# A change to a kernel

A Trainium2 kernel in Tile for eight cores. Each change is traced through the code before it is run; then its result is given, and at the end why.

## The inputs

From the reference program:

~~~python
D_MODEL = 1024
BATCH = 1
SEQ = 1024
DEPTH = 1
RET_HEADS = 4
RET_DK = 128
RET_DV = 256
RET_CHUNK = 128
SWA_HEADS = 8
SWA_KV_HEADS = 2
SWA_DH = 64
WINDOW = 128
D_FF = 4 * D_MODEL
EPS = 1e-6
RET_QK = RET_HEADS * RET_DK
RET_V = RET_HEADS * RET_DV
SWA_Q = SWA_HEADS * SWA_DH
SWA_KV = SWA_KV_HEADS * SWA_DH
IN_SPLITS = (RET_QK, RET_QK, RET_V, RET_V, SWA_Q, SWA_KV, SWA_KV, D_MODEL, D_MODEL)
D_IN = sum(IN_SPLITS)
SPLIT_IDX = tuple(int(i) for i in np.cumsum(IN_SPLITS)[:-1])
MIX_WIDTH = D_MODEL
POOL_WIDTH = MIX_WIDTH // 2
POOL_WINDOWS = (2, 4, 8, 16)
N_POOL_GROUPS = len(POOL_WINDOWS)
POOL_GROUP_WIDTH = POOL_WIDTH // N_POOL_GROUPS
ATTN_WIDTH = MIX_WIDTH - POOL_WIDTH
HEAD_DIM = 64
N_HEADS = ATTN_WIDTH // HEAD_DIM
IN_WIDTH = POOL_WIDTH + 3 * ATTN_WIDTH + N_HEADS
D_FF_2 = 4 * D_MODEL
BLOCK_Q = 128
LN_EPS = 1e-5
NEG_INF = -1e30
ALPHA = float((2.0 * DEPTH) ** 0.25)
BETA = float((8.0 * DEPTH) ** -0.25)
_drawn_inputs = setup_float32
def setup_float32(seed=0):
    out = dict(first_inputs(seed))
    for name, value in second_inputs(seed + 1).items():
        if name != "x":
            out[name + "_2"] = value
    return out
def setup_float32(seed=0):
    import zlib
    import numpy as np
    out = dict(_drawn_inputs(seed))
    spreads = {}
    factors = {'post_mix_norm': 3.557,
     'pre_mlp_norm': 4.133,
     'post_mlp_norm': 4.521,
     'b_f_2': 4.328,
     'pool_scale_2': 3.191,
     'ln2_b_2': 2.667}
    for name, (base, spread) in spreads.items():
        noise = np.random.default_rng([zlib.crc32(name.encode()), seed]).standard_normal(out[name].shape)
        drawn = base * np.exp(spread * noise) if base else spread * noise
        out[name] = __import__('jax').numpy.asarray(drawn.astype(out[name].dtype))
    for name, factor in factors.items():
        out[name] = (out[name] * factor).astype(out[name].dtype)
    return out
def setup_inputs():
    return {k: jnp.asarray(v).astype(jnp.bfloat16) for k, v in setup_float32(0).items()}
~~~

## The kernel

This version passes the check below. Parts that the changes do not touch are left out, as marked.

~~~python
import numpy as np
import ml_dtypes
from concourse import mybir
import concourse.bass as bass
from concourse.libnrt import CoreAddress
from concourse.replica_groups import get_dma_mask_from_physical, logical_to_physical_core_id
BF = mybir.dt.bfloat16
F32 = mybir.dt.float32
AF = mybir.ActivationFunctionType
ALU = mybir.AluOpType
AX = mybir.AxisListType
G8 = [list(range(8))]
EPS = 1e-6
LN_EPS = 1e-5
ALPHA = float(2.0 ** 0.25)
NEG = -1e30
WINS = (2, 4, 8, 16)
def input_shard_spec():
    ax = ("core_a", "core_b", "hbm")
    return {
        "w_up": (None, None, ax),
        "w_down": (None, ax, None),
        "w_mlp1_2": (None, None, ax),
        "w_mlp2_2": (None, ax, None),
        "sinks": (None, ax),
    }
def _tables():
    bf = ml_dtypes.bfloat16
    i = np.arange(128)
    ident = np.eye(128, dtype=np.float32)
    mqk = np.where(i[None, :] > i[:, None], NEG, 0.0).astype(np.float32)
    mkq = np.ascontiguousarray(mqk.T)
    common = np.concatenate([ident, mqk, mkq], axis=1).astype(bf)
    tri = (i[:, None] <= i[None, :]).astype(np.float32)
    ones = np.ones((128, 128), np.float32)
    fcommon = np.concatenate([tri, ones], axis=1)
    percore_f = np.zeros((8, 128, 131), np.float32)
    percore_b = np.zeros((8, 128, 512 + 1024), np.float32)
    k = np.arange(256)
# ... lines 40 to 65 left out
def kernel(tc, ins, outs):
    nc = tc.nc
    out = outs[0]
    common, fcommon, percore_f, percore_b = _tables()
    t_common = nc.inline_tensor(common, name="t_common")
    t_fcommon = nc.inline_tensor(fcommon, name="t_fcommon")
    t_pf = nc.inline_tensor(percore_f.reshape(8 * 128, 131), name="t_pf")
    t_pb = nc.inline_tensor(percore_b.reshape(8 * 128, 1536), name="t_pb")
    V, S, P, T = nc.vector, nc.scalar, nc.gpsimd, nc.tensor
    sp = nc.sync
    with tc.sbuf_pool(name="sb", bufs=1) as sb, tc.psum_pool(name="pa", bufs=2) as pa, tc.psum_pool(name="pb", bufs=4) as pb, tc.manual_schedule(engines={mybir.EngineType.PE, mybir.EngineType.DVE, mybir.EngineType.Activation}):
        def psA(name, shape=(128, 1024), dt=F32):
            return pa.tile(list(shape), dt, tag="A", name=name)
        def psB(name, shape=(128, 512), dt=F32):
            return pb.tile(list(shape), dt, tag="B", name=name)
        def st(name, shape, dt=BF, tag=None):
            return sb.tile(list(shape), dt, name=name, tag=tag or name)
        def dep(later, earlier, sync=True):
            tc.add_manual_dep(later.ins, earlier.ins.name, mybir.DependencyInfo(
                mybir.DependencyClass.Sync if sync else mybir.DependencyClass.NoSync, mybir.DependencyReason.DATA), reason="order")
        def load(dst, src, after=None, eng=None):
            d = (eng or sp).dma_start(out=dst, in_=src)
            if after is not None:
                dep(d, after)
            return d
        def table_set(name):
            S.preload_act_table_set(name)
        def bvec(name, src, n=1024, eng=None, tag=None, after=None):
            t = st("bv_" + name, [128, n], tag=tag)
            load(t[:], src.partition_broadcast(128), after, eng)
            return t
        def rsqrt(o, i, scale, epst):
            S.activation(out=o, in_=i, func=AF.Ln, scale=scale, bias=epst)
            S.activation(out=o, in_=o, func=AF.Exp, scale=-0.5)
        def allgather(name, mine, tag):
            ev = [st(f"{name}{j}", [128, 8] + list(m.shape[1:]), tag=f"{tag}{j}") for j, m in enumerate(mine)]
            with tc.collective(replica_groups=G8, shared_outs=[e[:] for e in ev], sems=len(ev)) as cc:
                for j, (e, m) in enumerate(zip(ev, mine)):
                    n = cc.remote_dma_broadcast_einops(e[:], m[:], remote_sem=cc.sems[j], repeat="R p k t -> S p R k t")
                    cc.wait_inc(cc.sems[j], n, acquire=[e[:]])
            return ev
        def alltoall(name, srcs, dsts):
            with tc.collective(replica_groups=G8, shared_outs=[d[:] for d in dsts], sems=len(dsts)) as cc:
                for j, (s_, d) in enumerate(zip(srcs, dsts)):
                    n = cc.remote_dma_broadcast_einops(d[:], s_[:], remote_sem=cc.sems[j], rearrange="R p S f -> S p R f")
                    cc.wait_inc(cc.sems[j], n, acquire=[d[:]])
        def tpiece(name, j, src, tag, big=False, eng=None):
            p = (psA if big else psB)(f"{name}_ps{j}", (128, 2, 128), BF)
            t = st(f"{name}{j}", [128, 2, 128], tag=f"{tag}{j}")
            for kk in range(2):
                T.transpose(out=p[:, kk, :], in_=src[:, kk * 128:(kk + 1) * 128], identity=ident)
            return t, (V.tensor_copy(out=t[:], in_=p[:]) if eng is V else S.copy(out=t[:], in_=p[:]))
        def tpieces(name, src, n, tag=None):
            return [tpiece(name, j, src[:, j * 256:(j + 1) * 256], tag or name)[0] for j in range(n)]
        wcount = [0]
        def warmup(n):
            wcount[0] += 1
            w_ = psA(f"warm{wcount[0]}")
            for _ in range(n):
                T.matmul(w_[:, 0:512], onesb[:], wrm[:], start=True, stop=True)
        Q4 = [slice(q * 256, (q + 1) * 256) for q in range(4)]
# ... lines 127 to 133 left out
        onesb = st("onesb", [128, 128])
# ... lines 135 to 144 left out
        def xk(k):
            return xT[k // 2][:, k % 2, :]
        def xblk(k, r):
            return xT[k // 2][:, k % 2, r * 128:(r + 1) * 128]
        def wslice(dst, off, n, o, after=None):
            load(dst[:, :, o:o + n], w_in[:, :, bass.ds(off, n)], after)
        def xload(k):
            return sp.dma_start_transpose(out=xr[k // 2][:, k % 2, :], in_=ins["x"][0][:, k * 128:(k + 1) * 128])
        gcol = st("gcol", [128, 8])
        S.dma_start(out=gcol[:], in_=ins["pre_mix_norm"][0].rearrange("(k p) -> p k", p=128))
        cm = st("cm", [128, 384])
        S.dma_start(out=cm[:], in_=t_common[:])
        ident, mqk, mkq = cm[:, 0:128], cm[:, 128:256], cm[:, 256:384]
# ... lines 158 to 169 left out
            m0 = xload(k)
        pf = st("pf", [128, 131], F32)
        pbt = st("pbt", [128, 1536])
        fc = st("fc", [128, 256], F32)
        sinkb = st("sinkb", [128, 1])
        sink = st("sink", [128, 1], F32)
        wslice(wv, pid * 128 + 1024, 128, 0)
# ... lines 177 to 191 left out
        x0 = st("x0", [128, 1024])
# ... lines 193 to 195 left out
        gpost = bvec("gpost", ins["post_mix_norm"][0])
        gpo = bvec("gpo", ins["post_mlp_norm"][0])
        bfv = bvec("bfv", ins["b_f_2"][0], 8)
        load(fc[:], t_fcommon[:])
        gpmc = st("gpmc", [128, 8])
        load(gpmc[:], ins["pre_mlp_norm"][0].rearrange("(k p) -> p k", p=128))
        warmup(12)
        gcf = st("gcf", [128, 8], F32)
        V.tensor_copy(out=gcf[:], in_=gcol[:])
# ... lines 205 to 214 left out
        def prj_mm(k, b):
            for h in range(2):
                o_ = prj[b][:, h * 512:(h + 1) * 512] if b < 2 else prs[h][:]
                T.matmul(o_, wq[:, k, b * 128:(b + 1) * 128], xk(k)[:, h * 512:(h + 1) * 512], start=(k == 0), stop=(k == 7))
        for k, b in [(0, 0), (1, 0), (0, 1), (1, 1), (2, 0), (2, 1), (3, 0), (3, 1), (0, 2), (1, 2), (2, 2), (3, 2)] + [(k, b) for k in range(4, 7) for b in (2, 0, 1)] + [(7, 2), (7, 0)]:
            prj_mm(k, b)
        V.tensor_copy(out=sink[:], in_=sinkb[:])
# ... lines 222 to 231 left out
        qks = st("qks", [128, 1024])
        ksT = st("ksT", [64, 1024])
        qsT = qks[0:64]
        def qks_ev(h):
            hs = slice(h * 512, (h + 1) * 512)
            V.tensor_tensor(out=qks[:, hs], in0=prs[h][:], in1=R0B[:, hs], op=ALU.mult)
            V.tensor_scalar(out=ksT[:, hs], in0=qks[64:128, hs], scalar1=0.125, scalar2=None, op0=ALU.mult)
        qks_ev(0)
        V.tensor_copy(out=kT[:], in_=prj[1][:])
        qks_ev(1)
        vt = st("vt", [128, 8, 128])
# ... lines 243 to 248 left out
        def pv_mm(r2):
            p = psB(f"pv{r2}", (128, 2, 256))
            if r2 == 0:
                for r in range(8):
                    T.matmul(p[:, 0, 192 + r:193 + r], acc[:, r * 128:(r + 1) * 128], onesb[:, 0:1], start=True, stop=True)
            for rr in range(2):
                for k in range(8):
                    T.matmul(p[:, rr, 0:192], xblk(k, 2 * r2 + rr), wv[:, k, :], start=(k == 0), stop=(k == 7))
            return p
        def vt_ev(p, r2):
            V.tensor_tensor(out=vt[:, 2 * r2:2 * r2 + 2, :], in0=p[:, :, 0:128], in1=r0q[:, 2 * r2:2 * r2 + 2].unsqueeze(2).broadcast_to([128, 2, 128]), op=ALU.mult)
        def vst_ev(p, r2):
            for rr in range(2):
                S.activation(out=vst[:, 2 * r2 + rr, 0:64], in_=p[:, rr, 128:192], func=AF.Copy, scale=r0t[:, 2 * r2 + rr:2 * r2 + rr + 1])
        S.copy(out=qT[:], in_=prj[0][:])
        pv0 = pv_mm(0)
        S.activation(out=r0q[:], in_=pv0[:, 0, 192:200], func=AF.Ln, scale=1.0 / 1024, bias=eps6[:])
        S.activation(out=r0t[:], in_=r0q[:], func=AF.Exp, scale=-0.5)
        S.activation(out=r0q[:], in_=r0q[:], func=AF.Exp, scale=-1.0)
# ... lines 268 to 291 left out
        def sw_exp(i2):
            for ii in range(4):
                i = i2 * 4 + ii
                S.activation(out=psw[:, i, :], in_=sw[i2][:, ii, :], func=AF.Exp, bias=nm[:, i:i + 1])
        sw_exp(0)
        ptile = st("ptile", [128, 8, 128])
# ... lines 298 to 303 left out
        kdec = st("kdec", [128, 8, 128])
# ... lines 305 to 307 left out
        S.activation(out=kdec[:], in_=pk[:], func=AF.Copy, scale=pf[:, 128:129])
        sw_exp(1)
        S.activation(out=es[:], in_=nm[:], func=AF.Exp, bias=sink[:])
        ss = st("ss", [128, 1], F32)
        S.activation(out=st("jk0", [128, 1024], tag="junk")[:], in_=x0[:], func=AF.Square, accum_out=ss[:])
# ... lines 313 to 321 left out
        def scan(lo, hi):
            for n in range(lo, hi):
                if n == 0:
                    V.tensor_copy(out=stf[:, 0, :], in_=kv[:, 0, :])
                else:
                    V.scalar_tensor_tensor(out=stf[:, n, :], in0=stf[:, n - 1, :], scalar=pf[:, 130:131], in1=kv[:, n, :], op0=ALU.mult, op1=ALU.add)
        pswT = st("pswT", [128, 8, 2, 128], tag="pt0")
        def sw_t(i4):
            pt = psB(f"pt{i4}", (128, 4, 2, 128), BF)
            for ii in range(4):
                for j in range(2):
                    T.transpose(out=pt[:, ii, j, :], in_=psw[:, i4 * 4 + ii, j * 128:(j + 1) * 128], identity=ident)
            if i4 == 0:
                V.tensor_copy(out=pswT[:, 0:4], in_=pt[:])
            else:
                S.copy(out=pswT[:, 4:8], in_=pt[:])
# ... lines 338 to 340 left out
        V.tensor_copy(out=stb[:], in_=stf[:])
        sw_t(1)
        sg_s = st("sg_s", [128, 8, 128])
        def g_part(r2):
            p = psB(f"pg{r2}", (128, 2, 128))
            for rr in range(2):
                for k in range(8):
                    T.matmul(p[:, rr, :], xblk(k, 2 * r2 + rr), wg[:, k, 0:128], start=(k == 0), stop=(k == 7))
            t = st(f"th{r2}", [128, 2, 128], tag=f"th{r2 % 2}")
            for rr in range(2):
                S.activation(out=t[:, rr, :], in_=p[:, rr, :], func=AF.Tanh, scale=r0h[:, 2 * r2 + rr:2 * r2 + rr + 1])
            V.scalar_tensor_tensor(out=sg_s[:, 2 * r2:2 * r2 + 2, :], in0=t[:], scalar=1.0, in1=p[:], op0=ALU.add, op1=ALU.mult)
# ... lines 353 to 359 left out
        V.tensor_tensor(out=den[:], in0=pvs[:, :, 64], in1=es[:], op=ALU.add)
        V.reciprocal(out=den[:], in_=den[:])
        sw_s = st("sw_s", [128, 8, 64])
        V.tensor_tensor(out=sw_s[:], in0=pvs[:, :, 0:64], in1=den[:].unsqueeze(2).broadcast_to([128, 8, 64]), op=ALU.mult)
# ... lines 364 to 369 left out
        o_s = st("o_s", [128, 8, 128])
        V.tensor_tensor(out=o_s[:], in0=po[:], in1=r0o[:].unsqueeze(2).broadcast_to([128, 8, 128]), op=ALU.mult)
# ... lines 372 to 383 left out
        def gt_part(r2):
            p = psB(f"pgt{r2}", (128, 2, 256))
            for rr in range(2):
                for k in range(8):
                    T.matmul(p[:, rr, :], xblk(k, 2 * r2 + rr), wg[:, k, 128:384], start=(k == 0), stop=(k == 7))
            for rr in range(2):
                S.activation(out=gt_s[:, 2 * r2 + rr, :], in_=p[:, rr, :], func=AF.Tanh, scale=r0h[:, 2 * r2 + rr:2 * r2 + rr + 1])
# ... lines 391 to 397 left out
        V.tensor_scalar(out=rst[:], in0=rst[:], scalar1=r0[:], scalar2=None, op0=ALU.mult)
        table_set("exp_and_others")
        gt_part(1)
        on = st("on", [128, 1024], tag="xrow")
# ... lines 402 to 414 left out
        V.tensor_copy(out=gpmf[:], in_=gpmc[:])
        def rms_bias(name, spt, c=None):
            b_ = st(name + "b", [128, 1], F32)
            V.tensor_tensor(out=b_[:], in0=spt[0][:], in1=spt[1][:], op=ALU.add)
            V.tensor_tensor(out=b_[:], in0=b_[:], in1=spt[2][:], op=ALU.add)
            V.tensor_scalar(out=b_[:], in0=b_[:], scalar1=1.0 / 1024 if c is None else c, scalar2=EPS, op0=ALU.mult, op1=ALU.add)
            return b_
        def rms_factor(name, spt, b_, c=None):
            l_ = st(name + "l", [128, 1], F32)
            S.activation(out=l_[:], in_=spt[3][:], func=AF.Ln, scale=1.0 / 1024 if c is None else c, bias=b_[:])
            return l_
        wup1 = st("wup1", [128, 8, 512])
# ... lines 427 to 431 left out
        wdn1 = st("wdn1", [128, 4, 1024])
# ... lines 433 to 442 left out
        V.tensor_scalar(out=sgf[:, 0:1024], in0=gtf[:, 0:1024], scalar1=0.5, scalar2=0.5, op0=ALU.mult, op1=ALU.add)
# ... lines 444 to 461 left out
        yg = st("yg", [128, 1024], F32, tag="f4")
# ... lines 463 to 471 left out
        S.activation(out=r1[:], in_=r1[:], func=AF.Exp, scale=-0.5)
        x1b = st("x1b", [128, 1024], tag="xrow2")
        warmup(6)
        x1T = []
        for q in range(4):
            V.scalar_tensor_tensor(out=x1b[:, Q4[q]], in0=yg[:, Q4[q]], scalar=r1[:], in1=x0[:, Q4[q]], op0=ALU.mult, op1=ALU.add)
            x1T.append(tpiece("x1T", q, x1b[:, Q4[q]], "mT")[0])
        warmup(6)
        x1 = st("x1", [128, 1024], F32, tag="xres0")
        V.scalar_tensor_tensor(out=x1[:], in0=yg[:], scalar=r1[:], in1=x0[:], op0=ALU.mult, op1=ALU.add)
        def mlp_up(name, xTm_, wup, ubias):
            xg_ = allgather(name + "x", xTm_, "xT")
            uT = st(name + "uT", [128, 4, 1024], tag="uT")
            for h in range(2):
                if h == 0:
                    pu = [psB(f"{name}u{f}")[:] for f in range(4)]
                else:
                    pa2 = [psA(f"{name}u{h}{a}", (128, 2, 512)) for a in range(2)]
                    pu = [pa2[f // 2][:, f % 2, :] for f in range(4)]
                for k in range(8):
                    for f in range(4):
                        mk = T.matmul(pu[f], wup[:, k, f * 128:(f + 1) * 128], xg_[k // 2][:, h * 4:(h + 1) * 4, k % 2, :], start=(k == 0), stop=(k == 7))
                if h == 0:
                    mark = mk
                for f in range(4):
                    rl = st(f"{name}rl{h}{f}", [128, 512], tag=f"rl{f}")
                    if ubias is None:
                        S.activation(out=rl[:], in_=pu[f], func=AF.Relu)
                    else:
                        S.activation(out=rl[:], in_=pu[f], func=AF.Relu, bias=ubias[:, f:f + 1])
                    V.tensor_tensor(out=uT[:, f, h * 512:(h + 1) * 512], in0=rl[:], in1=rl[:], op=ALU.mult)
            return uT, mark
        def mlp_down(name, uT, wdn, each):
            part = [st(f"{name}pt{c}", [128, 8, 256], tag=f"pt{c}") for c in range(4)]
            recv = [st(f"{name}rv{c}", [128, 8, 256], tag=f"xT{c}") for c in range(4)]
            for c in range(4):
                for s2 in range(4):
                    p = psB(f"{name}d{c}{s2}", (128, 2, 256))
                    for s in range(2):
                        so = (s2 * 2 + s) * 128
                        for f in range(4):
                            T.matmul(p[:, s, :], uT[:, f, so:so + 128], wdn[:, f, Q4[c]], start=(f == 0), stop=(f == 3))
                    if s2 % 2 == 0:
                        V.tensor_copy(out=part[c][:, s2 * 2:s2 * 2 + 2, :], in_=p[:])
                    else:
                        S.copy(out=part[c][:, s2 * 2:s2 * 2 + 2, :], in_=p[:])
            alltoall(name + "rs", part, recv)
            for c in range(4):
                v = psB(f"{name}v{c}", (128, 256))
                for r in range(8):
                    T.matmul(v[:], ident, recv[c][:, r, :], start=(r == 0), stop=(r == 7))
                each(c, v[:])
        uT1, mC = mlp_up("ma", x1T, wup1, None)
        w2 = ins["w_in_2"][0].rearrange("(k p) n -> p k n", p=128)
        w2a = st("w2a", [128, 8, 1024], tag="r2a")
        w2b = st("w2b", [128, 8, 520], tag="r2b")
        w2c = st("w2c", [128, 8, 512], tag="r2c")
# ... lines 529 to 543 left out
        S.activation(out=st("jk2", [128, 1024], tag="junk")[:], in_=x1[:], func=AF.Square, accum_out=ss2[:])
        lc2 = st("lc2", [128, 1], F32)
        S.activation(out=lc2[:], in_=ss2[:], func=AF.Ln, scale=1.0 / 1024, bias=eps6[:])
        c4 = st("c4", [128, 1], F32)
        S.activation(out=c4[:], in_=lc2[:], func=AF.Exp, scale=-2.0)
        V.tensor_scalar(out=c4[:], in0=c4[:], scalar1=1.0 / 1024, scalar2=None, op0=ALU.mult)
        V.tensor_scalar(out=lc2[:], in0=lc2[:], scalar1=-1.0, scalar2=None, op0=ALU.mult)
        sp3 = [st(f"sp3{q}", [128, 1], F32) for q in range(4)]
        vg = st("vg", [128, 1024], F32, tag="f4")
        t3 = []
        def each1(c, v):
            S.activation(out=st(f"jk3{c}", [128, 256], tag="junk")[:], in_=v, func=AF.Square, accum_out=sp3[c][:])
            if c == 2:
                t3.append(rms_bias("t3_", sp3, c4[:]))
            if c == 3:
                t3[0] = rms_factor("t3_", sp3, t3[0], c4[:])
            V.tensor_tensor(out=vg[:, Q4[c]], in0=v, in1=gpo[:, Q4[c]], op=ALU.mult)
        mlp_down("ma", uT1, wdn1, each1)
        t3 = t3[0]
        S.activation(out=t3[:], in_=t3[:], func=AF.Exp, scale=-0.5, bias=lc2[:])
        x2b = st("x2b", [128, 1024], tag="xrow")
        warmup(6)
        x2T = []
        for q in range(4):
            V.scalar_tensor_tensor(out=x2b[:, Q4[q]], in0=vg[:, Q4[q]], scalar=t3[:], in1=x1[:, Q4[q]], op0=ALU.mult, op1=ALU.add)
            x2T.append(tpiece("x2T", q, x2b[:, Q4[q]], "rowT")[0])
        lf_s = st("lf_s", [128, 8, 1], F32)
        lf_r = st("lf_r", [128, 8, 1], F32)
        qk_s = st("qk_s", [128, 8, 128], tag="stf")
        qk_r = st("qk_r", [128, 8, 128])
        v_s = st("v_s", [128, 8, 66])
        P.memset(v_s[:, :, 64:66], 1.0)
        va = st("va", [128, 8, 66])
        kTa = st("kTa", [67, 1024], tag="kT")
        qTa = st("qTa", [67, 1024], tag="qT")
        P.memset(qTa[64:67, :], 1.0)
        def x2k(k):
            return x2T[k // 2][:, k % 2, :]
        pfl = psA("pfl", (128, 8))
        pq_ = [psB(f"pq{b}", (128, 8, 64)) for b in range(2)]
        for k in range(8):
            T.matmul(pfl[:], x2k(k), w2b[:, k, 512:520], start=(k == 0), stop=(k == 7))
            for b in range(2):
                T.matmul(pq_[b][:].rearrange("p r f -> p (r f)"), x2k(k), w2a[:, k, b * 512:(b + 1) * 512], start=(k == 0), stop=(k == 7))
        fl = st("fl", [128, 8], F32)
        V.tensor_tensor(out=fl[:], in0=pfl[:], in1=bfv[:], op=ALU.add)
        fa = st("fa", [128, 8], F32)
        S.activation(out=fa[:], in_=fl[:], func=AF.Abs)
        S.activation(out=fa[:], in_=fa[:], func=AF.Exp, scale=-1.0)
        S.activation(out=fa[:], in_=fa[:], func=AF.Ln, bias=1.0)
        V.scalar_tensor_tensor(out=lf_s[:].rearrange("p r o -> p (r o)"), in0=fl[:], scalar=0.0, in1=fa[:], op0=ALU.min, op1=ALU.subtract)
        S.activation(out=qk_s[:, :, 0:64], in_=pq_[0][:], func=AF.Copy, scale=0.125)
        V.tensor_copy(out=qk_s[:, :, 64:128], in_=pq_[1][:])
        pvv = psB("pvv", (128, 8, 64))
        for k in range(8):
            T.matmul(pvv[:].rearrange("p r f -> p (r f)"), x2k(k), w2b[:, k, 0:512], start=(k == 0), stop=(k == 7))
        S.copy(out=v_s[:, :, 0:64], in_=pvv[:])
        alltoall("a2a3", [lf_s, qk_s, v_s], [lf_r, qk_r, va])
        u = st("u", [128, 512])
        pu_ = psB("pu", (128, 512))
        for k in range(8):
            T.matmul(pu_[:], x2k(k), w2c[:, k, :], start=(k == 0), stop=(k == 7))
        x2 = st("x2", [128, 1024], F32, tag="xres1")
        V.scalar_tensor_tensor(out=x2[:], in0=vg[:], scalar=t3[:], in1=x1[:], op0=ALU.mult, op1=ALU.add)
        S.copy(out=u[:], in_=pu_[:])
        halo = st("halo", [128, 512])
        with tc.collective(replica_groups=G8, shared_outs=[halo[:]], sems=1) as cc:
            n = cc.remote_dma_broadcast_einops(halo[:], u[112:128, :], remote_sem=cc.sems[0], repeat="R p f -> S (R p) f")
            cc.wait_inc(cc.sems[0], n, acquire=[halo[:]])
        lfr = lf_r[:].rearrange("p r o -> p (r o)")
        pcf = psA("pcf", (128, 8))
        T.matmul(pcf[:], fc[:, 0:128], lfr, start=True, stop=False)
        for m in range(7):
            T.matmul(pcf[:, m + 1:8], fc[:, 128:256], lfr[:, m:m + 1].broadcast_to([128, 7 - m]), start=False, stop=(m == 6))
        ncf = st("ncf", [128, 8], F32)
        V.tensor_scalar(out=ncf[:], in0=pcf[:], scalar1=-1.0, scalar2=None, op0=ALU.mult)
        ka = st("ka", [128, 8, 3])
        rem = st("rem", [128, 8], F32)
        V.tensor_copy(out=ka[:, :, 0], in_=ncf[:])
        V.tensor_tensor(out=rem[:], in0=ncf[:], in1=ka[:, :, 0], op=ALU.subtract)
        V.tensor_copy(out=ka[:, :, 1], in_=rem[:])
        V.tensor_tensor(out=rem[:], in0=rem[:], in1=ka[:, :, 1], op=ALU.subtract)
        V.tensor_copy(out=ka[:, :, 2], in_=rem[:])
        pka = psA("pka", (128, 8, 128), BF)
        for n in range(8):
            T.transpose(out=pka[64:67, n, :], in_=ka[:, n, :], identity=ident)
        V.tensor_copy(out=kTa[64:67, :], in_=pka[64:67].rearrange("p a b -> p (a b)"))
        ptk = psB("ptk", (128, 8, 128), BF)
        for n in range(8):
            mD = T.transpose(out=ptk[0:64, n, :], in_=qk_r[:, n, 64:128], identity=ident)
        V.tensor_copy(out=kTa[0:64, :], in_=ptk[0:64].rearrange("p a b -> p (a b)"))
        ptq = psB("ptq", (128, 8, 128), BF)
        for n in range(8):
            T.transpose(out=ptq[0:64, n, :], in_=qk_r[:, n, 0:64], identity=ident)
        S.copy(out=qTa[0:64, :], in_=ptq[0:64].rearrange("p a b -> p (a b)"))
        wup2 = st("wup2", [128, 8, 512], tag="wup1")
        wdn2 = st("wdn2", [128, 4, 1024], tag="wdn1")
        gl1 = st("gl1", [128, 8])
        bl1 = st("bl1", [128, 8])
        load(gl1[:], ins["ln1_g_2"][0].rearrange("(k p) -> p k", p=128), mC)
        load(bl1[:], ins["ln1_b_2"][0].rearrange("(k p) -> p k", p=128), mC)
        load(wup2[:], ins["w_mlp1_2"][0].rearrange("(k p) n -> p k n", p=128), mD)
        l1g = bvec("l1g", ins["ln1_g_2"][0], tag="bv_gpre", after=mC)
        l1b = bvec("l1b", ins["ln1_b_2"][0], tag="bv_gpost", after=mC)
        l2g = bvec("l2g", ins["ln2_g_2"][0], tag="bv_gpm", after=mC)
        l2b = bvec("l2b", ins["ln2_b_2"][0], tag="bv_gpo", after=mD)
        gl1f = st("gl1f", [128, 8], F32)
        nmx = st("nmx", [128, 8], F32)
        at_s = st("at_s", [128, 8, 64])
        sp_, pp, tpt, ptt, ov = {}, {}, {}, {}, {}
        def s_pass(i):
            p = psA(f"s{i}")
            sp_[i] = p
            w = (i + 1) * 128
            q_ = qTa[:, i * 128:(i + 1) * 128]
            for c0 in range(0, w, 512):
                c1 = min(c0 + 512, w)
                T.matmul(p[:, c0:c1], q_, kTa[:, c0:c1], start=True, stop=(c1 != w))
                if c1 == w:
                    T.matmul(p[:, i * 128:w], ident, mqk, start=False, stop=True)
        def row_max(i):
            V.tensor_reduce(out=nmx[:, i:i + 1], in_=sp_[i][:, 0:(i + 1) * 128], axis=AX.X, op=ALU.max, negate=True)
        def row_exp(i):
            w = (i + 1) * 128
            pp[i] = st(f"pr{i}", [128, 1024], tag=("vt", "ptile", "kdec")[i % 3])
            S.activation(out=pp[i][:, 0:w], in_=sp_[i][:, 0:w], func=AF.Exp, bias=nmx[:, i:i + 1])
        def row_t(i):
            tpt[i] = psB(f"tp{i}", (128, 8, 128), BF)
            for j in range(i + 1):
                T.transpose(out=tpt[i][:, j, :], in_=pp[i][:, j * 128:(j + 1) * 128], identity=ident)
        def row_ev(i, eng):
            ptt[i] = st(f"ptt{i}", [128, 8, 128], tag=("o_s", "sg_s", "qks")[i % 3])
            (S.copy if eng is S else V.tensor_copy)(out=ptt[i][:, 0:i + 1, :], in_=tpt[i][:, 0:i + 1, :])
        def row_pv(i):
            if i % 2:
                ov[i // 2] = psB(f"ov{i // 2}", (128, 2, 128))
            o_ = ov[i // 2]
            for j in range(i + 1):
                T.matmul(o_[:, i % 2, 0:65], ptt[i][:, j, :], va[:, j, 0:65], start=(j == 0), stop=(j == i))
        def norm(b):
            rec = st(f"rec{b}", [128, 2], F32)
            V.reciprocal(out=rec[:], in_=ov[b][:, :, 64])
            V.tensor_tensor(out=at_s[:, 2 * b:2 * b + 2, :], in0=ov[b][:, :, 0:64], in1=rec[:].unsqueeze(2).broadcast_to([128, 2, 64]), op=ALU.mult)
        s_pass(7); row_max(7); s_pass(6); row_max(6)
        row_exp(7); row_exp(6)
        row_t(7); s_pass(5); row_ev(7, S); row_max(5)
        row_t(6); row_ev(6, V); s_pass(4); row_max(4); row_exp(5); row_exp(4)
        row_pv(7); row_t(5); row_ev(5, V); row_pv(6); norm(3)
        s_pass(3); row_max(3); row_t(4); row_ev(4, S); row_exp(3); row_pv(5)
        s_pass(2); row_max(2); row_t(3); row_ev(3, V); row_exp(2); row_pv(4); norm(2)
        s_pass(1); row_max(1); row_t(2); row_ev(2, V); row_exp(1); row_pv(3)
        s_pass(0); row_max(0); row_t(1); row_ev(1, V); row_exp(0); row_pv(2); norm(1)
        mE = row_t(0); row_ev(0, V); row_pv(1); row_pv(0); norm(0)
        at_r = st("at_r", [128, 8, 64])
        alltoall("a2a4", [at_s], [at_r])
        dT = st("dT", [128, 4, 128])
        pd = psB("pd", (128, 4, 128))
        for g in range(4):
            gs = slice(g * 128, (g + 1) * 128)
            T.matmul(pd[:, g, :], u[:, gs], pbt[:, 512 + g * 128:640 + g * 128], start=True, stop=False)
            T.matmul(pd[:, g, :], halo[:, gs], pbt[:, 1024 + g * 128:1152 + g * 128], start=False, stop=True)
        V.tensor_copy(out=dT[:], in_=pd[:])
        pub = psA("pub", (128, 4))
        for f in range(4):
            for k in range(8):
                mF = T.matmul(pub[:, f:f + 1], wup2[:, k, f * 128:(f + 1) * 128], bl1[:, k:k + 1], start=(k == 0), stop=(k == 7))
        ubias = st("ubias", [128, 4], F32)
        load(wdn2[:], ins["w_mlp2_2"][0].rearrange("(k p) n -> p k n", p=128), mF)
        pp_ = psB("pp", (128, 4, 128))
        plT = st("plT", [128, 4, 128])
        for g in range(4):
            T.matmul(pp_[:, g, :], pw[:, g, :], dT[:, g, :], start=True, stop=True)
        for g in range(4):
            S.activation(out=plT[:, g, :], in_=pp_[:, g, :], func=AF.Copy, scale=pscf[:, g:g + 1])
        S.copy(out=ubias[:], in_=pub[:])
        V.tensor_copy(out=gl1f[:], in_=gl1[:])
        mix = [psB(f"mix{q}", (128, 256)) for q in range(4)]
        def mix_q(q, lo, hi):
            for k in range(lo, hi):
                l = plT[:, k, :] if k < 4 else atT[(k - 4) // 2][:, k % 2, :]
                T.matmul(mix[q][:], l, wo2[:, k, Q4[q]], start=(k == 0), stop=(k == 7))
        for q in range(4):
            mix_q(q, 0, 4)
        for k in range(8):
            V.tensor_scalar(out=wup2[:, k, :], in0=wup2[:, k, :], scalar1=gl1f[:, k:k + 1], scalar2=None, op0=ALU.mult)
        atf = at_r[:].rearrange("p r f -> p (r f)")
        atT = [tpiece("atT", j, atf[:, Q4[j]], "swT", True)[0] for j in range(2)]
        z1 = st("z1", [128, 1024], F32, tag="f4")
# ... lines 732 to 737 left out
        V.bn_aggr(out=mv1[:], in_=bs1[:])
        rs1 = st("rs1", [128, 1], F32)
        rsqrt(rs1[:], mv1[:, 1:2], 1.0, eps5[:])
        warmup(8)
        x3n = st("x3n", [128, 1024], tag="xrow2")
        x3T = []
        for q in range(4):
            V.tensor_scalar(out=x3n[:, Q4[q]], in0=z1[:, Q4[q]], scalar1=mv1[:, 0:1], scalar2=rs1[:], op0=ALU.subtract, op1=ALU.mult)
            x3T.append(tpiece("x3T", q, x3n[:, Q4[q]], "mT")[0])
        warmup(6)
        x3 = st("x3", [128, 1024], F32, tag="xres0")
        V.tensor_scalar(out=z1[:], in0=z1[:], scalar1=mv1[:, 0:1], scalar2=rs1[:], op0=ALU.subtract, op1=ALU.mult)
        V.tensor_tensor(out=x3[:], in0=z1[:], in1=l1g[:], op=ALU.mult)
        V.tensor_tensor(out=x3[:], in0=x3[:], in1=l1b[:], op=ALU.add)
# ... lines 752 to 757 left out
        def each2(c, v):
            V.scalar_tensor_tensor(out=z2[:, Q4[c]], in0=x3[:, Q4[c]], scalar=ALPHA, in1=v, op0=ALU.mult, op1=ALU.add)
            V.bn_stats(out=bs2[:, c, :], in_=z2[:, Q4[c]])
        mlp_down("mb", uT2, wdn2, each2)
        mv2 = st("mv2", [128, 2], F32)
        V.bn_aggr(out=mv2[:], in_=bs2[:])
        rs2 = st("rs2", [128, 1], F32)
        rsqrt(rs2[:], mv2[:, 1:2], 1.0, eps5[:])
        of = st("of", [128, 1024], F32, tag="f4")
        ob = [st(f"ob{h}", [128, 512], tag=("xrow", "xrow2")[h]) for h in range(2)]
        V.scalar_tensor_tensor(out=of[:], in0=z2[:], scalar=mv2[:, 0:1], in1=l2g[:], op0=ALU.subtract, op1=ALU.mult)
# ... lines 769 to 771 left out
        with tc.collective(replica_groups=G8, shared_outs=[o_[:] for o_ in oall], sems=2) as cc:
            for arm in tc.SwitchCoreId([mybir.EngineType.Pool], n=128):
                rank = arm.logical % 8
                base = arm.logical - rank
                def route(src_rank):
                    src = logical_to_physical_core_id(base + src_rank, arm.node_id_4)
                    dst = logical_to_physical_core_id(base, arm.node_id_4)
                    return get_dma_mask_from_physical(src, dst)
# ... lines 780 to 782 left out
                if rank == 0:
                    for h in range(2):
                        cc.wait_inc(cc.sems[h], sum(bin(route(r)).count("1") for r in range(8)), acquire=[oall[h][:]])
        for h in range(2):
            sp.dma_start(out=out[0][:, h * 512:(h + 1) * 512].rearrange("(r p) f -> p r f", p=128), in_=oall[h][:])
~~~

## The check

Each version is built for the chip and then run in the instruction-level simulator with its race detector on. The run must end, and the outputs must be finite and agree with the reference within bounds. A version can fail by a data race, a semaphore race, a deadlock, NaN or inf, wrong values, a read of memory that it has not written, or a refusal by the build. The simulator fills memory that was never written with NaN and refuses most reads of bytes that still belong to an earlier tile. Tile gives a tile its slot at its first write; tiles of one tag take their slots in the order in which the code first writes them, while other ready work may be reordered; a deadlock over slots is found when the kernel is built. The race detector takes semaphore waits and drains, with what follows from them, as order. Queue order serves between TensorE's matmuls and transposes, except in the row-tile case below; on another engine it does not order a compute instruction's write after an earlier compute instruction's read, whatever the distance. It also counts as data races, when nothing orders them, two engines on one PSUM bank and 32-partition quadrant, reads included; two matmuls from different row tiles of one tiling mode into one bank and quadrant; and two Pool instructions in which different Q7 cores both read or both write the same 16 partitions, the cores being counted from each operand's start partition. A wait on an engine's compute instruction covers its earlier compute instructions. Most reads of SBUF or PSUM bytes last written under another tensor's name are refused, padding included.

## Change 1, to the kernel above

~~~diff
--- before.py
+++ after.py
@@ -32,8 +32,7 @@
     mkq = np.ascontiguousarray(mqk.T)
     common = np.concatenate([ident, mqk, mkq], axis=1).astype(bf)
     tri = (i[:, None] <= i[None, :]).astype(np.float32)
-    ones = np.ones((128, 128), np.float32)
-    fcommon = np.concatenate([tri, ones], axis=1)
+    fcommon = tri.astype(bf)
     percore_f = np.zeros((8, 128, 131), np.float32)
     percore_b = np.zeros((8, 128, 512 + 1024), np.float32)
     k = np.arange(256)
@@ -170,7 +169,6 @@
             m0 = xload(k)
         pf = st("pf", [128, 131], F32)
         pbt = st("pbt", [128, 1536])
-        fc = st("fc", [128, 256], F32)
         sinkb = st("sinkb", [128, 1])
         sink = st("sink", [128, 1], F32)
         wslice(wv, pid * 128 + 1024, 128, 0)
@@ -196,7 +194,8 @@
         gpost = bvec("gpost", ins["post_mix_norm"][0])
         gpo = bvec("gpo", ins["post_mlp_norm"][0])
         bfv = bvec("bfv", ins["b_f_2"][0], 8)
-        load(fc[:], t_fcommon[:])
+        trib = st("trib", [128, 128])
+        load(trib[:], t_fcommon[:])
         gpmc = st("gpmc", [128, 8])
         load(gpmc[:], ins["pre_mlp_norm"][0].rearrange("(k p) -> p k", p=128))
         warmup(12)
@@ -478,7 +477,7 @@
             x1T.append(tpiece("x1T", q, x1b[:, Q4[q]], "mT")[0])
         warmup(6)
         x1 = st("x1", [128, 1024], F32, tag="xres0")
-        V.scalar_tensor_tensor(out=x1[:], in0=yg[:], scalar=r1[:], in1=x0[:], op0=ALU.mult, op1=ALU.add)
+        mC = V.scalar_tensor_tensor(out=x1[:], in0=yg[:], scalar=r1[:], in1=x0[:], op0=ALU.mult, op1=ALU.add)
         def mlp_up(name, xTm_, wup, ubias):
             xg_ = allgather(name + "x", xTm_, "xT")
             uT = st(name + "uT", [128, 4, 1024], tag="uT")
@@ -490,9 +489,7 @@
                     pu = [pa2[f // 2][:, f % 2, :] for f in range(4)]
                 for k in range(8):
                     for f in range(4):
-                        mk = T.matmul(pu[f], wup[:, k, f * 128:(f + 1) * 128], xg_[k // 2][:, h * 4:(h + 1) * 4, k % 2, :], start=(k == 0), stop=(k == 7))
-                if h == 0:
-                    mark = mk
+                        mark = T.matmul(pu[f], wup[:, k, f * 128:(f + 1) * 128], xg_[k // 2][:, h * 4:(h + 1) * 4, k % 2, :], start=(k == 0), stop=(k == 7))
                 for f in range(4):
                     rl = st(f"{name}rl{h}{f}", [128, 512], tag=f"rl{f}")
                     if ubias is None:
@@ -501,7 +498,7 @@
                         S.activation(out=rl[:], in_=pu[f], func=AF.Relu, bias=ubias[:, f:f + 1])
                     V.tensor_tensor(out=uT[:, f, h * 512:(h + 1) * 512], in0=rl[:], in1=rl[:], op=ALU.mult)
             return uT, mark
-        def mlp_down(name, uT, wdn, each):
+        def mlp_down(name, uT, wdn, each, mid=None):
             part = [st(f"{name}pt{c}", [128, 8, 256], tag=f"pt{c}") for c in range(4)]
             recv = [st(f"{name}rv{c}", [128, 8, 256], tag=f"xT{c}") for c in range(4)]
             for c in range(4):
@@ -516,12 +513,14 @@
                     else:
                         S.copy(out=part[c][:, s2 * 2:s2 * 2 + 2, :], in_=p[:])
             alltoall(name + "rs", part, recv)
+            if mid is not None:
+                mid()
             for c in range(4):
                 v = psB(f"{name}v{c}", (128, 256))
                 for r in range(8):
                     T.matmul(v[:], ident, recv[c][:, r, :], start=(r == 0), stop=(r == 7))
                 each(c, v[:])
-        uT1, mC = mlp_up("ma", x1T, wup1, None)
+        uT1, mU = mlp_up("ma", x1T, wup1, None)
         w2 = ins["w_in_2"][0].rearrange("(k p) n -> p k n", p=128)
         w2a = st("w2a", [128, 8, 1024], tag="r2a")
         w2b = st("w2b", [128, 8, 520], tag="r2b")
@@ -558,17 +557,27 @@
             if c == 3:
                 t3[0] = rms_factor("t3_", sp3, t3[0], c4[:])
             V.tensor_tensor(out=vg[:, Q4[c]], in0=v, in1=gpo[:, Q4[c]], op=ALU.mult)
-        mlp_down("ma", uT1, wdn1, each1)
+        wup2 = st("wup2", [128, 8, 512], tag="wup1")
+        gl1 = st("gl1", [128, 8])
+        bl1 = st("bl1", [128, 8])
+        load(gl1[:], ins["ln1_g_2"][0].rearrange("(k p) -> p k", p=128), mC)
+        load(bl1[:], ins["ln1_b_2"][0].rearrange("(k p) -> p k", p=128), mC)
+        load(wup2[:], ins["w_mlp1_2"][0].rearrange("(k p) n -> p k n", p=128), mU)
+        ubias = st("ubias", [128, 4], F32)
+        def fold_bias():
+            pub = psA("pub", (128, 4))
+            for f in range(4):
+                for k in range(8):
+                    T.matmul(pub[:, f:f + 1], wup2[:, k, f * 128:(f + 1) * 128], bl1[:, k:k + 1], start=(k == 0), stop=(k == 7))
+            S.copy(out=ubias[:], in_=pub[:])
+        mlp_down("ma", uT1, wdn1, each1, fold_bias)
         t3 = t3[0]
         S.activation(out=t3[:], in_=t3[:], func=AF.Exp, scale=-0.5, bias=lc2[:])
         x2b = st("x2b", [128, 1024], tag="xrow")
         warmup(6)
-        x2T = []
-        for q in range(4):
-            V.scalar_tensor_tensor(out=x2b[:, Q4[q]], in0=vg[:, Q4[q]], scalar=t3[:], in1=x1[:, Q4[q]], op0=ALU.mult, op1=ALU.add)
-            x2T.append(tpiece("x2T", q, x2b[:, Q4[q]], "rowT")[0])
-        lf_s = st("lf_s", [128, 8, 1], F32)
-        lf_r = st("lf_r", [128, 8, 1], F32)
+        lf_s = st("lf_s", [128, 8, 4])
+        lf_r = st("lf_r", [128, 8, 4])
+        V.memset(lf_s[:, :, 3:4], 0.0)
         qk_s = st("qk_s", [128, 8, 128], tag="stf")
         qk_r = st("qk_r", [128, 8, 128])
         v_s = st("v_s", [128, 8, 66])
@@ -577,21 +586,39 @@
         kTa = st("kTa", [67, 1024], tag="kT")
         qTa = st("qTa", [67, 1024], tag="qT")
         P.memset(qTa[64:67, :], 1.0)
+        x2T = []
         def x2k(k):
             return x2T[k // 2][:, k % 2, :]
-        pfl = psA("pfl", (128, 8))
+        def x2_piece(q):
+            V.scalar_tensor_tensor(out=x2b[:, Q4[q]], in0=vg[:, Q4[q]], scalar=t3[:], in1=x1[:, Q4[q]], op0=ALU.mult, op1=ALU.add)
+            x2T.append(tpiece("x2T", q, x2b[:, Q4[q]], "rowT", True)[0])
         pq_ = [psB(f"pq{b}", (128, 8, 64)) for b in range(2)]
-        for k in range(8):
+        pfl = psB("pfl", (128, 8))
+        def qk_mm(k):
             T.matmul(pfl[:], x2k(k), w2b[:, k, 512:520], start=(k == 0), stop=(k == 7))
             for b in range(2):
                 T.matmul(pq_[b][:].rearrange("p r f -> p (r f)"), x2k(k), w2a[:, k, b * 512:(b + 1) * 512], start=(k == 0), stop=(k == 7))
+        x2_piece(0)
+        x2_piece(1)
+        qk_mm(0); qk_mm(1)
+        x2_piece(2)
+        qk_mm(2); qk_mm(3)
+        x2_piece(3)
+        for k in range(4, 8):
+            qk_mm(k)
         fl = st("fl", [128, 8], F32)
         V.tensor_tensor(out=fl[:], in0=pfl[:], in1=bfv[:], op=ALU.add)
         fa = st("fa", [128, 8], F32)
         S.activation(out=fa[:], in_=fl[:], func=AF.Abs)
         S.activation(out=fa[:], in_=fa[:], func=AF.Exp, scale=-1.0)
         S.activation(out=fa[:], in_=fa[:], func=AF.Ln, bias=1.0)
-        V.scalar_tensor_tensor(out=lf_s[:].rearrange("p r o -> p (r o)"), in0=fl[:], scalar=0.0, in1=fa[:], op0=ALU.min, op1=ALU.subtract)
+        V.scalar_tensor_tensor(out=fl[:], in0=fl[:], scalar=0.0, in1=fa[:], op0=ALU.min, op1=ALU.subtract)
+        def split3(dst, src, rem):
+            V.tensor_copy(out=dst[:, :, 0], in_=src)
+            V.tensor_tensor(out=rem, in0=src, in1=dst[:, :, 0], op=ALU.subtract)
+            V.tensor_copy(out=dst[:, :, 1], in_=rem)
+            V.tensor_tensor(out=dst[:, :, 2], in0=rem, in1=dst[:, :, 1], op=ALU.subtract)
+        split3(lf_s, fl[:], fa[:])
         S.activation(out=qk_s[:, :, 0:64], in_=pq_[0][:], func=AF.Copy, scale=0.125)
         V.tensor_copy(out=qk_s[:, :, 64:128], in_=pq_[1][:])
         pvv = psB("pvv", (128, 8, 64))
@@ -599,60 +626,45 @@
             T.matmul(pvv[:].rearrange("p r f -> p (r f)"), x2k(k), w2b[:, k, 0:512], start=(k == 0), stop=(k == 7))
         S.copy(out=v_s[:, :, 0:64], in_=pvv[:])
         alltoall("a2a3", [lf_s, qk_s, v_s], [lf_r, qk_r, va])
-        u = st("u", [128, 512])
         pu_ = psB("pu", (128, 512))
-        for k in range(8):
-            T.matmul(pu_[:], x2k(k), w2c[:, k, :], start=(k == 0), stop=(k == 7))
-        x2 = st("x2", [128, 1024], F32, tag="xres1")
-        V.scalar_tensor_tensor(out=x2[:], in0=vg[:], scalar=t3[:], in1=x1[:], op0=ALU.mult, op1=ALU.add)
-        S.copy(out=u[:], in_=pu_[:])
-        halo = st("halo", [128, 512])
-        with tc.collective(replica_groups=G8, shared_outs=[halo[:]], sems=1) as cc:
-            n = cc.remote_dma_broadcast_einops(halo[:], u[112:128, :], remote_sem=cc.sems[0], repeat="R p f -> S (R p) f")
-            cc.wait_inc(cc.sems[0], n, acquire=[halo[:]])
-        lfr = lf_r[:].rearrange("p r o -> p (r o)")
-        pcf = psA("pcf", (128, 8))
-        T.matmul(pcf[:], fc[:, 0:128], lfr, start=True, stop=False)
+        def u_mm(lo, hi):
+            for k in range(lo, hi):
+                T.matmul(pu_[:], x2k(k), w2c[:, k, :], start=(k == 0), stop=(k == 7))
+        u_mm(0, 3)
+        pcf = psA("pcf", (128, 8, 4))
+        T.matmul(pcf[:], trib[:], lf_r[:], start=True, stop=False)
         for m in range(7):
-            T.matmul(pcf[:, m + 1:8], fc[:, 128:256], lfr[:, m:m + 1].broadcast_to([128, 7 - m]), start=False, stop=(m == 6))
+            T.matmul(pcf[:, m + 1:8, :], onesb[:], lf_r[:, m:m + 1, :].broadcast_to([128, 7 - m, 4]), start=False, stop=(m == 6))
         ncf = st("ncf", [128, 8], F32)
-        V.tensor_scalar(out=ncf[:], in0=pcf[:], scalar1=-1.0, scalar2=None, op0=ALU.mult)
+        V.tensor_reduce(out=ncf[:], in_=pcf[:], axis=AX.X, op=ALU.add, negate=True)
         ka = st("ka", [128, 8, 3])
         rem = st("rem", [128, 8], F32)
-        V.tensor_copy(out=ka[:, :, 0], in_=ncf[:])
-        V.tensor_tensor(out=rem[:], in0=ncf[:], in1=ka[:, :, 0], op=ALU.subtract)
-        V.tensor_copy(out=ka[:, :, 1], in_=rem[:])
-        V.tensor_tensor(out=rem[:], in0=rem[:], in1=ka[:, :, 1], op=ALU.subtract)
-        V.tensor_copy(out=ka[:, :, 2], in_=rem[:])
-        pka = psA("pka", (128, 8, 128), BF)
-        for n in range(8):
-            T.transpose(out=pka[64:67, n, :], in_=ka[:, n, :], identity=ident)
-        V.tensor_copy(out=kTa[64:67, :], in_=pka[64:67].rearrange("p a b -> p (a b)"))
-        ptk = psB("ptk", (128, 8, 128), BF)
-        for n in range(8):
-            mD = T.transpose(out=ptk[0:64, n, :], in_=qk_r[:, n, 64:128], identity=ident)
-        V.tensor_copy(out=kTa[0:64, :], in_=ptk[0:64].rearrange("p a b -> p (a b)"))
+        split3(ka, ncf[:], rem[:])
         ptq = psB("ptq", (128, 8, 128), BF)
         for n in range(8):
             T.transpose(out=ptq[0:64, n, :], in_=qk_r[:, n, 0:64], identity=ident)
         S.copy(out=qTa[0:64, :], in_=ptq[0:64].rearrange("p a b -> p (a b)"))
-        wup2 = st("wup2", [128, 8, 512], tag="wup1")
+        ptk = psB("ptk", (128, 8, 128), BF)
+        for n in range(8):
+            mD = T.transpose(out=ptk[0:64, n, :], in_=qk_r[:, n, 64:128], identity=ident)
+        pka = psA("pka", (128, 8, 128), BF)
+        for n in range(8):
+            T.transpose(out=pka[64:67, n, :], in_=ka[:, n, :], identity=ident)
+        V.tensor_copy(out=kTa[0:64, :], in_=ptk[0:64].rearrange("p a b -> p (a b)"))
+        V.tensor_copy(out=kTa[64:67, :], in_=pka[64:67].rearrange("p a b -> p (a b)"))
         wdn2 = st("wdn2", [128, 4, 1024], tag="wdn1")
-        gl1 = st("gl1", [128, 8])
-        bl1 = st("bl1", [128, 8])
-        load(gl1[:], ins["ln1_g_2"][0].rearrange("(k p) -> p k", p=128), mC)
-        load(bl1[:], ins["ln1_b_2"][0].rearrange("(k p) -> p k", p=128), mC)
-        load(wup2[:], ins["w_mlp1_2"][0].rearrange("(k p) n -> p k n", p=128), mD)
+        load(wdn2[:], ins["w_mlp2_2"][0].rearrange("(k p) n -> p k n", p=128), mD)
         l1g = bvec("l1g", ins["ln1_g_2"][0], tag="bv_gpre", after=mC)
         l1b = bvec("l1b", ins["ln1_b_2"][0], tag="bv_gpost", after=mC)
         l2g = bvec("l2g", ins["ln2_g_2"][0], tag="bv_gpm", after=mC)
         l2b = bvec("l2b", ins["ln2_b_2"][0], tag="bv_gpo", after=mD)
+        u_mm(3, 5)
         gl1f = st("gl1f", [128, 8], F32)
         nmx = st("nmx", [128, 8], F32)
         at_s = st("at_s", [128, 8, 64])
         sp_, pp, tpt, ptt, ov = {}, {}, {}, {}, {}
         def s_pass(i):
-            p = psA(f"s{i}")
+            p = (psB if i in (2, 3) else psA)(f"s{i}")
             sp_[i] = p
             w = (i + 1) * 128
             q_ = qTa[:, i * 128:(i + 1) * 128]
@@ -665,14 +677,14 @@
             V.tensor_reduce(out=nmx[:, i:i + 1], in_=sp_[i][:, 0:(i + 1) * 128], axis=AX.X, op=ALU.max, negate=True)
         def row_exp(i):
             w = (i + 1) * 128
-            pp[i] = st(f"pr{i}", [128, 1024], tag=("vt", "ptile", "kdec")[i % 3])
+            pp[i] = st(f"pr{i}", [128, 1024], tag=("vt", "ptile", "kdec")[(7, 6, 3, 5, 4, 2, 1, 0).index(i) % 3])
             S.activation(out=pp[i][:, 0:w], in_=sp_[i][:, 0:w], func=AF.Exp, bias=nmx[:, i:i + 1])
         def row_t(i):
             tpt[i] = psB(f"tp{i}", (128, 8, 128), BF)
             for j in range(i + 1):
                 T.transpose(out=tpt[i][:, j, :], in_=pp[i][:, j * 128:(j + 1) * 128], identity=ident)
         def row_ev(i, eng):
-            ptt[i] = st(f"ptt{i}", [128, 8, 128], tag=("o_s", "sg_s", "qks")[i % 3])
+            ptt[i] = st(f"ptt{i}", [128, 8, 128], tag={7: "o_s", 3: "sg_s", 6: "qks", 5: "o_s", 2: "ptx", 4: "qks", 1: "sg_s", 0: "ptx"}[i])
             (S.copy if eng is S else V.tensor_copy)(out=ptt[i][:, 0:i + 1, :], in_=tpt[i][:, 0:i + 1, :])
         def row_pv(i):
             if i % 2:
@@ -684,39 +696,46 @@
             rec = st(f"rec{b}", [128, 2], F32)
             V.reciprocal(out=rec[:], in_=ov[b][:, :, 64])
             V.tensor_tensor(out=at_s[:, 2 * b:2 * b + 2, :], in0=ov[b][:, :, 0:64], in1=rec[:].unsqueeze(2).broadcast_to([128, 2, 64]), op=ALU.mult)
-        s_pass(7); row_max(7); s_pass(6); row_max(6)
-        row_exp(7); row_exp(6)
-        row_t(7); s_pass(5); row_ev(7, S); row_max(5)
-        row_t(6); row_ev(6, V); s_pass(4); row_max(4); row_exp(5); row_exp(4)
-        row_pv(7); row_t(5); row_ev(5, V); row_pv(6); norm(3)
-        s_pass(3); row_max(3); row_t(4); row_ev(4, S); row_exp(3); row_pv(5)
-        s_pass(2); row_max(2); row_t(3); row_ev(3, V); row_exp(2); row_pv(4); norm(2)
-        s_pass(1); row_max(1); row_t(2); row_ev(2, V); row_exp(1); row_pv(3)
-        s_pass(0); row_max(0); row_t(1); row_ev(1, V); row_exp(0); row_pv(2); norm(1)
-        mE = row_t(0); row_ev(0, V); row_pv(1); row_pv(0); norm(0)
-        at_r = st("at_r", [128, 8, 64])
-        alltoall("a2a4", [at_s], [at_r])
+        u = st("u", [128, 512])
+        halo = st("halo", [128, 512])
         dT = st("dT", [128, 4, 128])
+        plT = st("plT", [128, 4, 128])
+        x2 = st("x2", [128, 1024], F32, tag="xres1")
+        s_pass(7); row_max(7); s_pass(6); row_max(6); s_pass(3); row_max(3)
+        u_mm(5, 8)
+        row_exp(7); row_exp(6); row_exp(3)
+        S.copy(out=u[:], in_=pu_[:])
+        with tc.collective(replica_groups=G8, shared_outs=[halo[:]], sems=1) as cc:
+            n = cc.remote_dma_broadcast_einops(halo[:], u[112:128, :], remote_sem=cc.sems[0], repeat="R p f -> S (R p) f")
+            cc.wait_inc(cc.sems[0], n, acquire=[halo[:]])
+        row_t(7); row_ev(7, V); s_pass(5); row_max(5); s_pass(4); row_max(4)
+        row_t(3); row_ev(3, S); row_t(6); row_ev(6, V)
+        row_pv(7); s_pass(2); row_max(2); row_exp(5); row_exp(4); row_exp(2)
+        row_pv(6); norm(3)
+        row_t(5); row_ev(5, V); row_t(2); row_ev(2, S); row_t(4); row_ev(4, S)
+        s_pass(1); row_max(1); s_pass(0); row_max(0); row_exp(1); row_exp(0)
+        row_pv(3); row_pv(2); norm(1)
+        row_pv(5); row_pv(4); norm(2)
+        row_t(1); row_ev(1, V)
         pd = psB("pd", (128, 4, 128))
         for g in range(4):
             gs = slice(g * 128, (g + 1) * 128)
             T.matmul(pd[:, g, :], u[:, gs], pbt[:, 512 + g * 128:640 + g * 128], start=True, stop=False)
             T.matmul(pd[:, g, :], halo[:, gs], pbt[:, 1024 + g * 128:1152 + g * 128], start=False, stop=True)
-        V.tensor_copy(out=dT[:], in_=pd[:])
-        pub = psA("pub", (128, 4))
-        for f in range(4):
-            for k in range(8):
-                mF = T.matmul(pub[:, f:f + 1], wup2[:, k, f * 128:(f + 1) * 128], bl1[:, k:k + 1], start=(k == 0), stop=(k == 7))
-        ubias = st("ubias", [128, 4], F32)
-        load(wdn2[:], ins["w_mlp2_2"][0].rearrange("(k p) n -> p k n", p=128), mF)
+        row_t(0); row_ev(0, V)
+        S.copy(out=dT[:], in_=pd[:])
+        row_pv(1); row_pv(0); norm(0)
+        at_r = st("at_r", [128, 8, 64])
+        alltoall("a2a4", [at_s], [at_r])
         pp_ = psB("pp", (128, 4, 128))
-        plT = st("plT", [128, 4, 128])
         for g in range(4):
             T.matmul(pp_[:, g, :], pw[:, g, :], dT[:, g, :], start=True, stop=True)
         for g in range(4):
             S.activation(out=plT[:, g, :], in_=pp_[:, g, :], func=AF.Copy, scale=pscf[:, g:g + 1])
-        S.copy(out=ubias[:], in_=pub[:])
+        V.scalar_tensor_tensor(out=x2[:], in0=vg[:], scalar=t3[:], in1=x1[:], op0=ALU.mult, op1=ALU.add)
         V.tensor_copy(out=gl1f[:], in_=gl1[:])
+        for k in range(8):
+            V.tensor_scalar(out=wup2[:, k, :], in0=wup2[:, k, :], scalar1=gl1f[:, k:k + 1], scalar2=None, op0=ALU.mult)
         mix = [psB(f"mix{q}", (128, 256)) for q in range(4)]
         def mix_q(q, lo, hi):
             for k in range(lo, hi):
@@ -724,8 +743,6 @@
                 T.matmul(mix[q][:], l, wo2[:, k, Q4[q]], start=(k == 0), stop=(k == 7))
         for q in range(4):
             mix_q(q, 0, 4)
-        for k in range(8):
-            V.tensor_scalar(out=wup2[:, k, :], in0=wup2[:, k, :], scalar1=gl1f[:, k:k + 1], scalar2=None, op0=ALU.mult)
         atf = at_r[:].rearrange("p r f -> p (r f)")
         atT = [tpiece("atT", j, atf[:, Q4[j]], "swT", True)[0] for j in range(2)]
         z1 = st("z1", [128, 1024], F32, tag="f4")
@@ -738,12 +755,13 @@
         V.bn_aggr(out=mv1[:], in_=bs1[:])
         rs1 = st("rs1", [128, 1], F32)
         rsqrt(rs1[:], mv1[:, 1:2], 1.0, eps5[:])
-        warmup(8)
+        warmup(14)
         x3n = st("x3n", [128, 1024], tag="xrow2")
         x3T = []
         for q in range(4):
             V.tensor_scalar(out=x3n[:, Q4[q]], in0=z1[:, Q4[q]], scalar1=mv1[:, 0:1], scalar2=rs1[:], op0=ALU.subtract, op1=ALU.mult)
             x3T.append(tpiece("x3T", q, x3n[:, Q4[q]], "mT")[0])
+            warmup(1)
         warmup(6)
         x3 = st("x3", [128, 1024], F32, tag="xres0")
         V.tensor_scalar(out=z1[:], in0=z1[:], scalar1=mv1[:, 0:1], scalar2=rs1[:], op0=ALU.subtract, op1=ALU.mult)
~~~

### Trace

**Step 1. Hunks in order.**
1. `_tables`: `fcommon` shrinks from fp32 [128,256] to bf16 [128,128].
2. `fc` goes, and `trib` (bf16, 256 B) is loaded in its place.
3. `mC` becomes the DVE instruction that writes `x1`.
4. `mlp_up` returns its last matmul. `mlp_down` gains `mid`, called after its all-to-all.
5. `wup2`, `gl1`, `bl1` loads and the `pub`/`ubias` fold move into the first MLP.
6. `lf_s`/`lf_r` become bf16 [128,8,4]. `x2T_ps` goes to tag A and `pfl` to tag B; `qk_mm` interleaves with the pieces.
7. `split3` is added. `pcf` becomes (128,8,4), summed by `tensor_reduce`.
8. `pu_` accumulates in three parts; the `ptq`/`ptk`/`pka` order changes; `wdn2` loads after `mD`.
9. `s3` and `s2` move to tag B. `pp`/`ptt` tags are remapped, with a new tag `ptx` (2048 B).
10. The attention schedule is rewritten; halo moves inside it, `pd` before `a2a4`, `x2` after.
11. `wup2` scaling moves earlier and the warmups change.

**Step 2. Table and names.** Does anything still read `fc`? The printed uses were the two `pcf` matmul lines, both replaced. `bf` is bound at the top of `_tables`, and `trib` has shape [128,128] and dtype BF, like `t_fcommon`. The rest of `_tables` is left out, and no guess is made there. The printed `mE` and `mF` have no remaining printed reader.

**Step 3. Early `wup2`.** Can the load overwrite `wup1` while it is read? The tag `wup1` has one buffer, so `wup2` takes its slot only after all `mlp_up("ma")` matmuls, and `mU` is the last of these. `fold_bias` reads `wup2` on PE after the down matmuls, and the load depends only on earlier PE work, so no cycle forms. Lines 529 to 543 are left out; loads there were traced earlier.

Is the fold made with unscaled weights, as before? `pub` is read out by `S.copy(out=ubias[:], in_=pub[:])`, and the `wup2` scaling stands much later, after `gl1f` is copied. The scaling writes the same tile that `pub` read, so that order is tracked. Each `pub` column finishes its eight matmuls before the next `start`; clearing written-bits leaves finished data, as the Trainium skill's PSUM page states (bits, not data).

**Step 4. `mC` moved.** It only delays loads. No wait that protected data rested on `mC` alone.

**Step 5. Projections.** `qk_mm(0)` and `qk_mm(1)` use `x2T[0]`; 2 and 3 use `x2T[1]`; 4 to 7 use pieces 2 and 3. At each call the list is long enough. Tag A holds two pieces; piece 2 waits for the ACT copy of piece 0, which needs only earlier PE work. `pfl`, `pq0` and `pq1` each own a bank, so interleaved groups do not clear one another.

**Step 6. `lf_s` bytes.** Columns 0, 1 and 2 come from `split3` and column 3 from `V.memset(lf_s[:, :, 3:4], 0.0)`. All 32 values per partition are written before the send. In `split3`, `fa` is `rem` after `fa` was consumed as `in1`. First remainder: `fl - b0`; then `b1 = bf16(rem)`; then `b2 = rem - b1`. Three bf16 parts carry about 24 bits.

**Step 7. `pcf`.** The first matmul covers 8×4 columns, `start=True`. m=0 adds to columns 1..7 a broadcast [128,7,4]; m=3 adds to 4..7, [128,4,4]; m=6 adds to 7, [128,1,4], with `stop`. Operands are all bf16 and ones and zeros are exact. `tensor_reduce` over X with add and negate gives minus the sum in fp32 [128,8], matching the former `-pcf`. Does this accumulate in low precision? `ncf` is F32, with an fp32 PSUM source, so no.

**Step 8. Slots of tag B.** First writes run: `pfl`, `pq0`, `pq1`, `pvv`, `pu_`, `ptq`, `ptk`, `s3`, `tp7`, `tp3`, `tp6`, `ov3`, `s2`, `tp5`, `tp2`, `tp4`, `ov1`, `ov2`, `tp1`, `pd`, `tp0`, `ov0`, `pp`, then `mix`. Taken in turn over four slots:
- `pu_` follows `pfl` (freed by `fl`); `ptq` and `ptk` follow `pq0` and `pq1`; `s3` follows `pvv`.
- `tp7` follows `pu_`, freed by the `u` copy on ACT. That copy needs `u_mm(5, 8)`, which PE issues before `row_t(7)`. This closes.
- `tp3` follows `ptq`, `tp6` follows `ptk`, `ov3` follows `s3` (after `row_exp(3)`), and `s2` follows `tp7` (after `row_ev(7, V)`).
- `tp5` follows `tp3`, `tp2` follows `tp6`, and `tp4` follows `ov3`, freed by `norm(3)`, whose `row_pv(6)` precedes `tp5` on PE.
- `ov1` follows `s2`, `ov2` follows `tp5`, `tp1` follows `tp2`, `pd` follows `tp4`, `tp0` follows `ov1`, `ov0` follows `ov2`. Every release rests on earlier PE entries.
- `pp` follows `tp1`, and `mix0` follows `pd` through the ACT copy of `dT`; `mix2` follows `ov0` through `norm(0)`.

**Step 9. Cross-queue order.** ACT: exp 7, 6, 3, `u`, ev3, exp 5, 4, 2, ev2, ev4, exp 1, 0, `dT`. ev3 needs `row_t(3)`, behind `s5` and `s4`; these need exp7 and exp6 for tag A, already earlier on ACT. `row_exp(5)` takes `vt` after `row_t(7)`, `row_exp(4)` takes `ptile` after `row_t(6)`, and `row_exp(2)` takes `kdec` after `row_t(3)`. The last, `row_exp(0)`, takes `ptile` after `row_t(4)`. DVE: ev7, max5, max4, ev6, max2, `norm(3)`, ev5, max1, max0, `norm(1)`, `norm(2)`, ev1, ev0, `norm(0)`; each needs PE work that no later DVE entry holds back.

**Step 10. `ptt` tags.** `o_s`: 7 then 5, after `row_pv(7)`. `qks`: 6 then 4, after `row_pv(6)`. `sg_s`: 3 then 1, after `row_pv(3)`. `ptx`: 2 then 0, after `row_pv(2)`. All those products precede `row_t(1)` on PE. `row_pv` runs odd before even in every pair, so `ov` exists before its even use.

**Step 11. One-bank scores.** `s3` has w=512: one matmul over 0:512 with `stop=False`, then the mask at 384:512 closes. `s2` has w=384. Both fit the 512-column tile; `row_max` and `row_exp` read the same w.

**Step 12. Halo and late reads.** The halo send still follows the copy of `u`, and collectives keep the order a2a3, halo, a2a4. `pd` reads `halo` after the acquire; peers send after their own `u` copies, with no dependence back on `pd`. `dT` is now copied by ACT, legal from PSUM. `x2` reads `vg` in tag `f4` before `z1` takes that tag; `x1` in `xres0` lives until `x3`.

**Step 13. Remaining.** `kTa` is written at 0:64, then 64:67, both before `s7`. The two Pool memsets remain, unchanged neighbours. Space grows by 2048 + 256 − 1024 + 64 B; the total cannot be formed from the lines printed. Added warmups use tag A and have no readers.

**Step 14. Weighing.** No fault was reached. The riskiest new access is `tp7` taking a tag-B slot beside the long-lived `pu_` and `s3`; it is closed by `u_mm(5, 8)` and `S.copy(out=u[:], in_=pu_[:])` standing ahead of `row_t(7)`. The remaining doubt is SBUF space and left-out lines. The forecast is that the version will pass.

Verdict before the run: it passes the check (chance of passing: 84 in 100).

### Result

The version passed the check.

## Why change 1 passed

A near version deadlocked:

~~~text
concourse.bass_interp.DeadlockException: Deadlock detected!
Tile pr3_1557 (needed by I-1558, InstActivation from kernel.py::681) is waiting for a slot of tag 'vt' of pool 'sb' (bufs=1); all of that tag's slots are held by pr6_1555.
Tile s4_1580 (needed by I-1581, InstMatmult from kernel.py::673) is waiting for a slot of tag 'A' of pool 'pa' (bufs=2); all of that tag's slots are held by s3_1546, s5_1575.
If the tiles on a line above must be live at the same time, raise bufs= for their tag or give some of them another tag.
Core 0, ins I-1559, InstTensorCopy from kernel.py::707 deadlocked waiting for instruction I-1558, InstActivation from kernel.py::681 to start in instruction I-1559
[cut]
~~~

From that version to this one:

~~~diff
--- before.py
+++ after.py
@@ -665,5 +665,5 @@
         sp_, pp, tpt, ptt, ov = {}, {}, {}, {}, {}
         def s_pass(i):
-            p = psA(f"s{i}")
+            p = (psB if i in (2, 3) else psA)(f"s{i}")
             sp_[i] = p
             w = (i + 1) * 128
@@ -678,5 +678,5 @@
         def row_exp(i):
             w = (i + 1) * 128
-            pp[i] = st(f"pr{i}", [128, 1024], tag=("vt", "ptile", "kdec")[i % 3])
+            pp[i] = st(f"pr{i}", [128, 1024], tag=("vt", "ptile", "kdec")[(7, 6, 3, 5, 4, 2, 1, 0).index(i) % 3])
             S.activation(out=pp[i][:, 0:w], in_=sp_[i][:, 0:w], func=AF.Exp, bias=nmx[:, i:i + 1])
         def row_t(i):
@@ -685,5 +685,5 @@
                 T.transpose(out=tpt[i][:, j, :], in_=pp[i][:, j * 128:(j + 1) * 128], identity=ident)
         def row_ev(i, eng):
-            ptt[i] = st(f"ptt{i}", [128, 8, 128], tag=("o_s", "sg_s", "qks")[i % 3])
+            ptt[i] = st(f"ptt{i}", [128, 8, 128], tag={7: "o_s", 3: "sg_s", 6: "qks", 5: "o_s", 2: "ptx", 4: "qks", 1: "sg_s", 0: "ptx"}[i])
             (S.copy if eng is S else V.tensor_copy)(out=ptt[i][:, 0:i + 1, :], in_=tpt[i][:, 0:i + 1, :])
         def row_pv(i):
~~~

The risk is one-buffer tags and two-buffer tag `A` against program order on PE and ACT. Row 3 now runs in the first group: `row_exp(7); row_exp(6); row_exp(3)`, while PE issues `s_pass(4)` and then `row_t(3)` before `row_t(6)`.

In the near version `i % 3` gave both pr6 and pr3 the tag `vt`. The message says pr3 waits for pr6. pr6 is released by `row_t(6)`, which PE issues after `s_pass(4)`; s4 waits for a slot held by s3 and s5, and s3 is released only by `row_exp(3)`. That closes the cycle. The `u` copy (I-1559) merely queues behind I-1558. The deciding rule, that a slot returns only after its tile's last reader, comes from the message and the code.

Now `(7, 6, 3, 5, 4, 2, 1, 0).index(i) % 3` gives 7, 6 and 3 the tags `vt`, `ptile` and `kdec`, so `row_exp(3)` waits for no later transpose. Moving s3 to `psB` also takes it out of s4's way; alone that would not do, since `row_t(3)` would still wait for `row_t(6)` (not run).

The third hunk matters too: under `i % 3`, ptt3 and ptt6 share `o_s`. `row_ev(6, V)` would wait for `row_pv(3)`, which PE issues after `row_pv(6)` (not run).

On a chip. No chip run of this version is shown, and a pass in the simulator leaves that open.

The trace in hindsight. The forecast was right. Steps 9 and 10 decided it, walking the exp and `ptt` tags against queue order.

Step 3, "loads there were traced earlier": no step traced the loads left out there. Step 4, "It only delays loads": this holds of `mC` as a dependency, but read of the move it is false: the `x1` write stands before the matmul that was `mC`, so those loads may start earlier.

Step 8, "`tp7` follows `pu_`, freed by the `u` copy", assumed strict rotation. `s_pass(7)` reads `qTa` and `kTa`, so ptq and ptk are already copied out before `row_t(7)`; `tp7` need not wait for `pu_`. Step 14 therefore named the wrong riskiest access; the `pp` tags were riskier.

The result settles the doubt over space and left-out lines.

To carry over. When a software-pipelined order is rearranged, list the tiles of each single-buffer tag in their new first-write order, and check that each earlier tile's last reader is issued before anything that the next tile's writer holds up.
